# A change to a kernel

A Trainium2 kernel in raw Bass. Each change is traced through the code before it is run; then its result is given, and at the end why.

## The inputs

From the reference program:

~~~python
D_MODEL = 1024
BATCH = 1
SEQ = 256
DEPTH = 2
DEC_BATCH = 8
DEC_SEQ = 4
PAST_LEN = 2048
PAGE_SIZE = 128
N_MIXERS = 2
N_A_LAYERS = (DEPTH + 1) // 2
N_B_LAYERS = DEPTH // 2
D_RNN = D_MODEL
N_RG_BLOCKS = 16
RG_BLOCK = D_RNN // N_RG_BLOCKS
RG_CONV_W = 4
RG_C = 8.0
D_CONV = D_MODEL
CONF_CONV_W = 31
N_KEYS = 128
N_EXPERTS = N_KEYS * N_KEYS
N_RHEADS = 8
D_KEY = 256
D_HALF = D_KEY // 2
TOPK = 16
EXPERT_BLOCK = 128
EPS = 1e-6
kernel_name = 'hawk_conformer_peer_hybrid_step'
~~~

The reference program's inputs, by name, type and shape:

~~~text
x_prompt: float32 [1, 256, 1024]
x_sample: float32 [8, 4, 1024]
state_rglru_h: float32 [1, 8, 1024]
state_rglru_conv: float32 [1, 8, 3, 1024]
state_conformer_conv: float32 [1, 8, 30, 1024]
norm_mix: float32 [2, 1024]
norm_ffn: float32 [2, 1024]
norm_final: float32 [1024]
rg_w_in: float32 [1, 1024, 2048]
rg_conv_w: float32 [1, 4, 1024]
rg_conv_b: float32 [1, 1024]
rg_w_a: float32 [1, 16, 64, 64]
rg_b_a: float32 [1, 1024]
rg_w_i: float32 [1, 16, 64, 64]
rg_b_i: float32 [1, 1024]
rg_lambda: float32 [1, 1024]
rg_w_out: float32 [1, 1024, 1024]
cf_w_pw1: float32 [1, 1024, 2048]
cf_b_pw1: float32 [1, 2048]
cf_dw_w: float32 [1, 31, 1024]
cf_dw_b: float32 [1, 1024]
cf_ln_g: float32 [1, 1024]
cf_ln_b: float32 [1, 1024]
cf_w_pw2: float32 [1, 1024, 1024]
cf_b_pw2: float32 [1, 1024]
peer_w_q: float32 [2, 1024, 2048]
peer_sub_keys: float32 [2, 8, 2, 128, 128]
peer_u: float32 [2, 16384, 1024]
peer_v: float32 [2, 16384, 1024]
~~~

## The kernel

This version passes the check below. Parts that the changes do not touch are left out, as marked.

~~~python
from contextlib import ExitStack
import concourse.bass as bass
from concourse import mybir
ALU = mybir.AluOpType
ACT = mybir.ActivationFunctionType
AX_X = mybir.AxisListType.X
F32 = mybir.dt.float32
F32R = mybir.dt.float32r
BF16 = mybir.dt.bfloat16
U32 = mybir.dt.uint32
P = 128
D = 1024
CH = D // P
TP = 256
NSEQ, SL = 8, 4
# ... lines 16 to 22 stand in the diff
EPS = 1e-6
RG_C = 8.0
LOWEST = -3.0e38
DEPTH = 2
SLOTS = 4
LEAD = 3
HT = 64
HS = 36
BLOCKS = ((0, HS), (HS, HT), (HT, HT + HS), (HT + HS, 2 * HT))
IN0, IN_N = 0, 16
OUT0, OUT_N = 16, 8
Q0, Q_N = 24, 16
UA0 = 40
STREAM_V = ((104, 1), (136, 3), (232, 1), (264, 1))
def layer_slabs():
# ... lines 38 to 43 left out
    for part in parts:
        lo, hi = BLOCKS[part[1]]
        if part[0] == "U":
            slabs += [("U", 136 + 3 * ((e - HT) // 2) + 1 + e % 2, e) for e in range(lo, hi)]
        else:
            start, stride = STREAM_V[2 * (lo // HT) + part[2]]
            slabs += [("V", start + stride * ((e % HT) // 2), e, part[3]) for e in range(lo, hi, 2)]
    return slabs
LAYER = layer_slabs()
SLABS = len(LAYER)
TOTAL = DEPTH * SLABS
PASSES = 5
PASS_HALF = (0, 1, 0, 1, 0)
PASS_ENDS = [max(r for r, s in enumerate(LAYER) if s[0] == "V" and s[3] == p) for p in range(PASSES)]
PASS_STARTS = [min(r for r, s in enumerate(LAYER) if s[0] == "V" and s[3] == p) for p in range(PASSES)]
V_AT = [r for r, s in enumerate(LAYER) if s[0] == "V"]
# ... lines 60 to 67 stand in the diff
GATES = sum(GCH)
ROUTED = 76
def gate_schedule():
    at = []
    for b in range(4):
# ... lines 73 to 80 left out
        for c in range(GCH[b]):
            while done <= total * c / GCH[b] and r < last:
                r += 1
                done += room[r - first]
# ... lines 85 to 91 stand in the diff
SQ_ACT = {0: 4, 1: 12, 2: 16, 5: 24, 6: 32, 7: 36}
SQ_DVE = {0: 4, 2: 5, 7: 6}
SRC_LRU, SRC_MIX, SRC_FFN, SRC_FINAL = 0, 2 * CH, (CH, 3 * CH), 4 * CH
PIVOT = 4
PUB_MIX, PUB_OUT, PUB_RAW, PUB_FFN = (0, 4), (1, 5), (2, 6), (3, 7)
READS = 2 * (CH - 1)
# ... lines 98 to 103 stand in the diff
COLS, _n = {}, 0
for _name, _w in (("norm_mix", 16), ("norm_ffn", 16), ("norm_final", 8), ("rg_conv_w", 32),
                  ("rg_conv_b", 8), ("rg_b_a", 8), ("rg_b_i", 8), ("rg_lambda", 8),
                  ("cf_b_pw1", 16), ("cf_dw_w", CF_W * 8), ("cf_dw_b", 8), ("cf_ln_g", 8),
                  ("cf_ln_b", 8), ("cf_b_pw2", 8), ("state_h", 64), ("state_conv", 192)):
    COLS[_name] = _n
    _n += _w
NCOL = _n
EXT = TP + RG_W - 1 + NSEQ * (SL + RG_W - 1)
EXT_S = TP + RG_W - 1
ZEXT = TP + CF_W - 1 + NSEQ * (SL + CF_W - 1)
ZEXT_S = TP + CF_W - 1
ZROW = SL + CF_W - 1
def build(nc, x0, stream, cols_d, keys_d, blocks_d, cstate_d, y_d, h_d, rgc_d, cfp_d, cfs_d):
    with ExitStack() as ctx:
        def sb(name, shape, dt=F32):
            return ctx.enter_context(nc.sbuf_tensor(name, shape, dt))
        def sem(name):
            return ctx.enter_context(nc.semaphore(name))
# ... lines 123 to 132 left out
        cols = sb("cols", [P, NCOL])
        decay = sb("decay", [P, 2, CH])
        iota = sb("iota", [P, KEYS])
        ident = sb("ident", [P, P])
        ones = sb("ones", [P, P])
        rstd = sb("rstd", [P, T])
# ... lines 139 to 144 left out
        flat = hidden[:, :, :].rearrange("p a t -> p (a t)")
        def view(base, lo, *dims):
            n = 1
            for d in dims:
                n *= d
            v = base[:, lo:lo + n]
            names = "abcd"[:len(dims)]
            if len(dims) > 1:
                v = v.rearrange(f"p ({' '.join(names)}) -> p {' '.join(names)}",
                                **dict(zip(names, dims)))
            return v
        CT = CH * T
        gate = view(flat, 0, CH, T)
        xc = view(flat, CT, CH, T)
        r_h = view(flat, 2 * CT, CH, T)
        i_g = view(flat, 3 * CT, CH, T)
        a_g = view(flat, 4 * CT, CH, T)
# ... lines 162 to 173 stand in the diff
        scores = [view(flat, SCORE_SLOT * T + u * GROUPS * KEYS, (GROUPS, GROUPS, 4)[u], KEYS) for u in range(3)]
        top_v = [view(flat, TOP_SLOT * T + u * GROUPS * TOPK, (GROUPS, GROUPS, 4)[u], TOPK) for u in range(3)]
        top_i = [view(flat, TOP_SLOT * T + TOPS + u * GROUPS * TOPK, (GROUPS, GROUPS, 4)[u], TOPK).bitcast(U32)
                 for u in range(3)]
        A, B, C, E = 0, 2304, 4352, 6400
        work_f = work[:, :]
        work_b = work[:, :].bitcast(BF16)
        sq = view(work_f, A, CH, T)
# ... lines 182 to 188 stand in the diff
        best = [view(work_f, E, h, TOPK) for h in (HEADS, HEADS, 2)]
        pos = [view(work_f, E + 128, h, TOPK).bitcast(U32) for h in (HEADS, HEADS, 2)]
        pos_ab = [view(work_f, E + 256, 2, h, TOPK).bitcast(U32) for h in (HEADS, HEADS, 2)]
        pos_f = [view(work_b, 2 * (E + 512), h, 2, TOPK) for h in (HEADS, HEADS, 2)]
        top_f = [view(work_b, 2 * (E + 640), 2 * h, TOPK, 2) for h in (HEADS, HEADS, 2)]
        hot = [view(work_b, 2 * C, 2 * h, TOPK, TOPK) for h in (HEADS, HEADS, 2)]
        iota_rep = view(work_b, 2 * (E + 896), KEYS, 2)
        picks_b = view(work_b, 2 * (E + 1024), 2, T)
        gate_terms = view(work_b, 2 * (E + 1312), TERMS, T)
        iota_a = view(work_b, 2 * (E + 1744), TOPK, TOPK)
        def onehot_views(b, buf):
            base, tok, n = 2 * (C, B)[buf], GTOK[b], BLOCKS[b][1] - BLOCKS[b][0]
            j = view(work_b, base, tok // 2, KEYS, 2)
            mask = view(work_b, base + tok * KEYS, tok // 2, n, 2)
# ... lines 203 to 218 left out
        slab_used = sem("slab_used")
# ... lines 220 to 222 left out
        loaded = sem("loaded")
        loaded_l = sem("loaded_l")
        consts_ready = sem("consts_ready")
        x_updated = sem("x_updated")
# ... lines 227 to 232 stand in the diff
        act_hi_ready = sem("act_hi_ready")
        act_lo_ready = sem("act_lo_ready")
        act_read = sem("act_read")
# ... lines 236 to 242 left out
        decay_exp = sem("decay_exp")
        decay_ready = sem("decay_ready")
        lru_act = sem("lru_act")
        lru_dve = sem("lru_dve")
# ... lines 247 to 255 left out
        expanded = sem("expanded")
        gated = sem("gated")
        g_hi_ready = sem("g_hi_ready")
# ... lines 259 to 264 stand in the diff
        side_ready = sem("side_ready")
        cv_ready = sem("cv_ready")
# ... lines 267 to 275 left out
        def per_token(v, shape):
            return v.rearrange("p (a two) -> p a two", two=2).unsqueeze(2).to_broadcast(shape)
# ... lines 278 to 287 left out
        def block_of(r):
            e = LAYER[r][2]
            return 2 * (e // HT) + (e % HT >= HS)
        @block.sync
        def _(sp):
            for n in range(TOTAL):
# ... lines 294 to 298 left out
                if n == 0:
                    sp.dma_start(cols[:, :], cols_d).then_inc(loaded, 16)
                if n == 1:
                    for half in range(2):
                        h4 = slice(4 * half, 4 * half + 4)
                        sp.dma_start(x[:, h4, :], x0[:, h4, :]).then_inc(x_in[half], 16)
                if n == SLOTS - 1:
                    sp.wait_ge(consts_ready, 3)
# ... lines 307 to 311 left out
            for c in range(CH):
                sp.wait_ge(src_ready, SRC_FINAL + c + 1)
                sp.dma_start(y_d[:, c, :], sq[:, c, :]).then_inc(stored, 16)
# ... lines 315 to 317 left out
        def _(pool):
            nc.gpsimd.memset(ones[:, :], 1.0).then_inc(consts_ready, 1)
            nc.gpsimd.memset(ident[:, :], 0.0).then_inc(consts_ready, 1)
            nc.gpsimd.memset(blocks, 0.0).then_inc(consts_ready, 1)
            nc.gpsimd.iota(iota[:, :], pattern=[[1, KEYS]], base=0, channel_multiplier=0,
                           allow_small_or_imprecise_dtypes=True).then_inc(consts_ready, 1)
            pool.wait_ge(consts_ready, 4)
# ... lines 325 to 336 stand in the diff
                for k in range(SIDE_TAPS):
                    if c:
                        act.wait_ge(tap_added, SIDE_TAPS * (c - 1) + k + 1)
                    nc.scalar.activation(diag[:, k, :], ident[:, :], ACT.Copy,
                                         scale=col("cf_dw_w", k * CH + c)).then_inc(diag_ready, 1)
            def side_taps(c):
# ... lines 343 to 345 left out
                for s in range(2):
                    k = SIDE_TAPS + s
                    w, src = col("cf_dw_w", k * CH + c), z_ext[:, c, k:k + TP]
                    if s:
                        ins = nc.scalar.activation(cv_side[:, c % 2, s, :], src, ACT.Copy, scale=w)
                    else:
                        ins = nc.scalar.activation(cv_side[:, c % 2, s, :], src, ACT.Identity, scale=w,
                                                   bias=col("cf_dw_b", c))
                ins.then_inc(side_ready, 1)
            def store_state(n):
                if n == 0:
                    act.wait_ge(evacuated[1], USES + USE_Q)
                    act.dma_start(cfp_d, z_ext[:, :, ZEXT_S - (CF_W - 1):ZEXT_S]).then_inc(stored, 16)
                elif n <= CH:
                    c = n - 1
                    act.dma_start(cfs_d[:, c], z_ext[:, c, ZEXT_S:ZEXT].rearrange(
                        "p (s w) -> p s w", s=NSEQ)[:, :, SL:]).then_inc(stored, 16)
            def split(n):
# ... lines 364 to 367 left out
                if n >= SLOTS:
                    act.wait_ge(slab_used, n - SLOTS + 1)
                nc.scalar.copy(w_hi[:, m, :], land[:, m, :]).then_inc(w_hi_ready, 1)
            def square(c, x_count):
                act.wait_ge(x_updated, x_count)
                nc.scalar.activation(sq[:, c, :], x[:, c, :], ACT.Square).then_inc(sq_act, 1)
            def root(n):
                act.wait_ge(summed, n + 1)
                nc.scalar.activation(rstd[:, :], ps[:, NORM, 0:T], ACT.Sqrt, bias=EPS,
                                     scale=1.0 / D).then_inc(std_ready, 1)
            def raw_hi(c, name, c0):
                nc.scalar.activation(act_hi[:, c, :], x[:, c, :], ACT.Copy,
                                     scale=col(name, c0 + c)).then_inc(act_hi_ready, 1)
            def publish(ready, base):
                for c in range(CH):
                    act.wait_ge(ready, base + c + 1)
                    nc.scalar.copy(act_hi[:, c, :], sq[:, c, :]).then_inc(act_hi_ready, 1)
            def layer(L):
                base = L * SLABS
                use = L * USES
                def used(r):
                    act.wait_ge(slab_used, base + r + 1)
# ... lines 390 to 394 left out
                else:
                    act.wait_ge(loaded, 16)
                    for c in range(CH):
                        if c % 4 == 0:
                            act.wait_ge(x_in[c // 4], 16)
# ... lines 400 to 406 stand in the diff
                        if n == 0:
                            root(SUM_MIX[0])
                        if n < CH:
# ... lines 410 to 414 left out
                            nc.scalar.activation(xc[:, c, 0:TP], ext[:, c, 0:TP], ACT.Identity, bias=b, scale=w)
                            nc.scalar.activation(
                                xc[:, c, TP:T].rearrange("p (s w) -> p s w", s=NSEQ),
                                ext[:, c, EXT_S:EXT].rearrange("p (s w) -> p s w", s=NSEQ)[:, :, 0:SL],
                                ACT.Identity, bias=b, scale=w).then_inc(tap_first, 1)
                        if 4 <= n < 4 + CH:
                            k = n - 4
                            for m, (dst, bias) in enumerate(((r_h, "rg_b_a"), (i_g, "rg_b_i"))):
                                act.wait_ge(block_done, 2 * k + m + 1)
                                nc.scalar.activation(dst[:, k, :], ps[:, gate_bank(2 * k + m), 0:T], ACT.Sigmoid,
                                                     bias=col(bias, k)).then_inc(block_read, 1)
                        if 5 <= n < 5 + CH:
# ... lines 427 to 430 left out
                            nc.scalar.activation(u_g[:, k, :], r_h[:, k, :], ACT.Tanh,
                                                 scale=decay[:, 1, k:k + 1]).then_inc(lru_act, 1)
                        if n in (12, 13):
# ... lines 434 to 443 stand in the diff
                        part = gate[:, 4 * half:4 * half + 4, :]
                        nc.scalar.activation(part, part, ACT.Gelu_apprx_tanh).then_inc(gelu_ready, 1)
                    publish(src_ready, SRC_LRU)
                else:
                    for n in range(IN_N):
                        split(base + IN0 + n + LEAD)
# ... lines 450 to 452 left out
                        used(IN0 + n)
# ... lines 454 to 456 left out
                        nc.scalar.activation(glu_gate[:, c % 2, :], ps[:, LIN, 0:T], ACT.Sigmoid,
                                             bias=col("cf_b_pw1", CH + c)).then_inc(evacuated[0], 1)
                        if c == CH - 1:
                            act.wait_ge(summed, SUM_PIVOT + 1)
                            nc.scalar.activation(pivot, ps[:, ACC, 0:T], ACT.Copy,
                                                 scale=1.0 / (PIVOT * P)).then_inc(std_ready, 1)
# ... lines 463 to 465 left out
                    for c in range(CH):
                        act.wait_ge(centred, c + 1)
                        nc.scalar.activation(sq_cf[:, c, :], cv[:, c, :], ACT.Square).then_inc(sq_act, 1)
                    act.wait_ge(summed, SUM_MEAN + 1)
                    nc.scalar.activation(mean, ps[:, ACC, 0:T], ACT.Copy,
                                         scale=1.0 / D).then_inc(std_ready, 1)
                    act.wait_ge(var_ready, 1)
                    nc.scalar.activation(rstd[:, :], var, ACT.Sqrt, bias=EPS).then_inc(std_ready, 1)
                    for c in range(CH):
                        act.wait_ge(scaled, c + 1)
                        nc.scalar.activation(sq[:, c, :], cv[:, c, :], ACT.Silu,
                                             bias=col("cf_ln_b", c),
                                             scale=col("cf_ln_g", c)).then_inc(silu_ready, 1)
                        act.wait_ge(silu_ready, c + 1)
                        nc.scalar.copy(act_hi[:, c, :], sq[:, c, :]).then_inc(act_hi_ready, 1)
# ... lines 481 to 500 left out
                for n in range(Q_N):
# ... lines 502 to 504 left out
                    if n == RAW - 1:
                        for c in range(CH):
# ... lines 507 to 511 left out
                            nc.scalar.copy(act_hi[:, c, :], sq[:, c, :]).then_inc(act_hi_ready, 1)
# ... lines 513 to 526 left out
                for r in range(UA0, SLABS):
                    kind = LAYER[r][0]
                    if r + 1 < SLABS and LAYER[r + 1][0] == "V":
                        v, b = V_INDEX[r + 1], block_of(r + 1)
                        ring = 2 * (v % 2)
                        if v >= 2:
                            act.wait_ge(slab_used, base + V_AT[v - 2] + 1)
                        elif L:
                            act.wait_ge(slab_used, base)
# ... lines 536 to 550 left out
                    for u in range(3):
                        if r == EXP_AT[u]:
                            act.wait_ge(best_ready, 3 * L + u + 1)
                            powers = picks_tok[:, u, 2, :] if u < 2 else picks_smp[:, 2, :]
                            nc.scalar.activation(powers, powers, ACT.Exp).then_inc(exp_ready, 1)
                    if kind == "U":
# ... lines 557 to 562 left out
                        if e >= HT:
                            freed = max(V_INDEX[q] for q in V_AT if LAYER[q][2] == (e - HT) // 2 * 2)
                            act.wait_ge(g_lo_ready, PAIRS * L + freed + 1)
# ... lines 566 to 576 stand in the diff
                square(c, X_ALL * DEPTH - 3 + c)
            root(SUM_FINAL)
        @block.tensor
        def _(pe):
            def column_sum(src, ready, count, bank, chunks=CH):
                for c in range(chunks):
                    pe.wait_ge(ready, count + c + 1)
                    mm = nc.tensor.matmul(ps[:, bank, 0:T], ones[:, :], src[:, c, :],
                                          start=(c == 0), stop=(c == chunks - 1))
                mm.then_inc(summed, 1)
            def sum_chunk(c, start, stop):
                return nc.tensor.matmul(ps[:, NORM, 0:T], ones[:, :], sq[:, c, :], start=start, stop=stop)
            def late_sum(n, early):
# ... lines 590 to 593 left out
                else:
                    for c in range(4):
                        pe.wait_ge(sq_act, SQ_ACT[n] - 3 + c)
# ... lines 597 to 602 left out
            def linear(n, bank, read, count, published=None, reads=False):
# ... lines 604 to 614 left out
                mm.then_inc(slab_used, 1)
            def v_slab(L, r):
# ... lines 617 to 626 left out
                if first or last:
# ... lines 628 to 634 left out
                    mm.then_inc(slab_used, 1)
                else:
# ... lines 637 to 639 left out
                    mm.then_inc(slab_used, 1)
# ... lines 641 to 652 left out
            def conv_taps(c):
# ... lines 654 to 656 left out
                for k in range(SIDE_TAPS):
                    pe.wait_ge(diag_ready, SIDE_TAPS * c + k + 1)
                    nc.tensor.matmul(ps[:, NORM + c % 2, 0:TP], diag[:, k, :], z_ext[:, c, k:k + TP],
                                     start=(k == 0), stop=(k == SIDE_TAPS - 1)).then_inc(tap_added, 1)
# ... lines 661 to 670 left out
            def first_out(L):
                base = L * SLABS + OUT0
# ... lines 673 to 677 left out
                for c in range(CH):
                    pe.wait_ge(act_lo_ready, PUB_OUT[L] * CH + c + 1)
                    for n in range(3):
                        mm = three_terms(ps[:, out_bank(n), 0:T], slice(c * P, c * P + P), (base + n) % SLOTS,
                                         act_hi[:, c, :], act_lo[:, c, :], c == 0, c == CH - 1)
                        if c == CH - 1:
                            mm.then_inc(slab_used, 1)
            def score(L, b):
                if b == 0:
                    pe.wait_ge(loaded_l, 16 * (5, 7)[L])
                if b < 2:
                    pe.wait_ge(raw_read, L * RAW + (4, RAW)[b])
                if b:
                    for k in range(2):
                        pe.wait_ge(evacuated[k], L * USES + USE_Q + 2 * b + 2 - RAW // 2)
# ... lines 693 to 705 left out
            def turn_picks(L, u):
                pe.wait_ge(consts_ready, 5)
# ... lines 708 to 713 left out
            def layer(L):
                base = L * SLABS
# ... lines 716 to 718 left out
                for n in range(IN_N):
# ... lines 720 to 726 left out
                    if L == 0 and n == 1:
                        for c in range(CH):
                            pe.wait_ge((sq_act, sq_dve)[c // 4], c % 4 + 1)
# ... lines 730 to 739 left out
                if L == 1:
                    for c in range(CH):
# ... lines 742 to 744 left out
                        mm = nc.tensor.matmul(ps[:, ACC, 0:T], ones[:, :], cv[:, c, :],
# ... lines 746 to 748 left out
                        pe.wait_ge(sq_act, SQ_ACT[SUM_VAR] - CH + c + 1)
                        mm = nc.tensor.matmul(ps[:, ACC + 1, 0:T], ones[:, :], sq_cf[:, c, :],
                                              start=(c == 0), stop=(c == CH - 1))
                    mm.then_inc(summed, 1)
                sums = SUM_FFN[L]
# ... lines 754 to 764 stand in the diff
                               PUB_RAW[L] if n == 0 else None)
                    elif n < RAW:
                        linear(base + Q0 + n, out_bank(n), raw_read, L * RAW + n - 2, None, n == RAW - 1)
                    elif n < RAW + 2:
                        linear(base + Q0 + n, n % 2, raw_read, L * RAW + n - 2, PUB_FFN[L] if n == RAW else None)
                    else:
# ... lines 771 to 776 stand in the diff
                chunk = 0
                for r in range(UA0, SLABS):
                    if LAYER[r][0] == "U":
                        i = U_INDEX[r]
                        linear(base + r, i % 2, evacuated[i % 2], use + USE_U + i // 2)
# ... lines 782 to 794 left out
            pe.wait_ge(consts_ready, 1)
# ... lines 796 to 799 left out
        def _(dve):
            steps = [0]
            V = nc.vector
            def did(ins):
                steps[0] += 1
                ins.then_inc(step, 1)
            def settle():
                dve.wait_ge(step, steps[0])
            def invert(n):
                dve.wait_ge(std_ready, n + 1)
                did(V.reciprocal(rstd[:, :], rstd[:, :]))
                settle()
            def raw_lo(c, name, c0, published):
                dve.wait_ge(act_hi_ready, published * CH + c + 1)
# ... lines 814 to 821 stand in the diff
            def publish(n, chunks=range(CH)):
                for c in chunks:
                    dve.wait_ge(act_hi_ready, n * CH + c + 1)
                    V.tensor_tensor(act_lo[:, c, :], sq[:, c, :], act_hi[:, c, :].bitcast(F32),
                                    ALU.subtract).then_inc(act_lo_ready, 1)
            def decay_columns():
                lam, s, e = col("rg_lambda", 0, CH), decay[:, 0, :], decay[:, 1, :]
                t = [view(work_f, E + CH * k, CH) for k in range(5)]
                did(V.tensor_scalar(t[0], lam, -1.0, None, ALU.mult))
                settle()
                did(V.tensor_tensor(t[1], lam, t[0], ALU.max))
                settle()
                V.tensor_scalar(s, t[1], -1.0, None, ALU.mult).then_inc(decay_exp, 1)
                dve.wait_ge(decay_exp, 2)
                did(V.tensor_scalar(t[1], e, 2.0, None, ALU.add))
                settle()
                did(V.reciprocal(t[2], t[1]))
                settle()
                did(V.tensor_tensor(t[1], e, t[2], ALU.mult))
                settle()
                did(V.tensor_tensor(t[2], t[1], t[1], ALU.mult))
                settle()
                did(V.tensor_scalar(t[3], t[2], 1.0 / 19, None, ALU.mult))
                for odd in range(17, 1, -2):
                    settle()
                    did(V.scalar_tensor_tensor(out=t[3], in0=t[3], scalar=1.0 / odd, in1=t[2],
                                               op0=ALU.add, op1=ALU.mult))
                settle()
                did(V.scalar_tensor_tensor(out=t[4], in0=t[3], scalar=1.0, in1=t[1],
                                           op0=ALU.add, op1=ALU.mult))
                did(V.tensor_scalar(t[2], t[0], 0.0, None, ALU.max))
                settle()
                did(V.scalar_tensor_tensor(out=t[3], in0=t[4], scalar=2.0, in1=t[2],
                                           op0=ALU.mult, op1=ALU.add))
                settle()
                did(V.tensor_scalar(decay[:, 0, :], t[3], -RG_C, None, ALU.mult))
                V.tensor_scalar(decay[:, 1, :], t[3], RG_C, None, ALU.mult).then_inc(decay_ready, 1)
            def seqs(v):
                return v.rearrange("p (s w) -> p s w", s=NSEQ)
            def rg_mixer():
                def evacuate(n):
                    c, out = n % CH, ps[:, out_bank(n), 0:T]
                    dve.wait_ge(slab_used, IN0 + n + 1)
# ... lines 865 to 868 left out
                    else:
                        ins = V.tensor_tensor(gate[:, c, :], out, rstd[:, :], ALU.mult)
                    ins.then_inc(evacuated[n % 2], 1)
                def conv(c):
                    dve.wait_ge(tap_first, c + 1)
                    for k in range(1, RG_W):
                        w = col("rg_conv_w", k * CH + c)
                        did(V.scalar_tensor_tensor(out=xc[:, c, 0:TP], in0=ext[:, c, k:k + TP], scalar=w,
                                                   in1=xc[:, c, 0:TP], op0=ALU.mult, op1=ALU.add))
                        ins = V.scalar_tensor_tensor(
                            out=seqs(xc[:, c, TP:T]), in0=seqs(ext[:, c, EXT_S:EXT])[:, :, k:k + SL], scalar=w,
                            in1=seqs(xc[:, c, TP:T]), op0=ALU.mult, op1=ALU.add)
                        if k == RG_W - 1:
                            ins.then_inc(conv_done, 1)
# ... lines 883 to 889 stand in the diff
                    evacuate(n)
                    if 1 <= n <= CH:
                        conv(n - 1)
                    if 5 <= n < 5 + CH:
# ... lines 894 to 896 left out
                        did(V.tensor_tensor(i_g[:, c, :], i_g[:, c, :], xc[:, c, :], ALU.mult))
                evacuate(IN_N - 1)
                V.tensor_copy(rg_last[:, :, 0, :], ext[:, :, TP:EXT_S]).then_inc(states_ready, 1)
# ... lines 900 to 916 stand in the diff
                u_first = u_g[:, :, TP:T].rearrange("p c (s w) -> p c s w", s=NSEQ)[:, :, :, 0]
                for half in range(2):
                    h4 = slice(4 * half, 4 * half + 4)
                    did(V.tensor_tensor(carry[:, h4, :], a_first[:, h4, :], h0[:, h4, :], ALU.mult))
                    dve.wait_ge(lru_act, 2 * CH + half + 1)
                    did(V.tensor_tensor(u_g[:, h4, :], u_g[:, h4, :], i_g[:, h4, :], ALU.mult))
                    settle()
                    did(V.tensor_tensor(u_first[:, h4, :], u_first[:, h4, :], carry[:, h4, :], ALU.add))
                    did(V.memset(a_first[:, h4, :], 0.0))
                    did(V.memset(a_g[:, h4, 0:1], 0.0))
                    settle()
                    did(V.tensor_tensor_scan(r_h[:, h4, :].rearrange("p c t -> p (c t)"),
# ... lines 929 to 934 stand in the diff
                        V.tensor_tensor(sq[:, c, :], r_h[:, c, :], gate[:, c, :],
                                        ALU.mult).then_inc(src_ready, 1)
                    publish(PUB_OUT[0], range(4 * half, 4 * half + 4))
                V.tensor_copy(h_last[:, :, 0:1], r_h[:, :, TP - 1:TP]).then_inc(states_ready, 1)
                V.tensor_copy(h_last[:, :, 1:],
                              r_h[:, :, TP:T].rearrange("p c (s w) -> p c s w", s=NSEQ)[:, :, :, SL - 1]
                              ).then_inc(states_ready, 1)
            def conformer():
                def glu(c):
                    dve.wait_ge(slab_used, SLABS + IN0 + 2 * c + 2)
                    dve.wait_ge(evacuated[0], USES + USE_IN + c + 1)
                    b = col("cf_b_pw1", c)
                    V.scalar_tensor_tensor(out=z_ext[:, c, CF_W - 1:ZEXT_S], in0=ps[:, LIN + 1, 0:TP],
                                           scalar=b, in1=glu_gate[:, c % 2, 0:TP],
                                           op0=ALU.add, op1=ALU.mult).then_inc(glu_ready, 1)
                    V.scalar_tensor_tensor(
                        out=seqs(z_ext[:, c, ZEXT_S:ZEXT])[:, :, CF_W - 1:],
                        in0=seqs(ps[:, LIN + 1, TP:T]), scalar=b, in1=seqs(glu_gate[:, c % 2, TP:T]),
                        op0=ALU.add, op1=ALU.mult).then_inc(evacuated[1], 1)
                def tap(c, k, dst, add):
                    return V.scalar_tensor_tensor(out=dst, in0=z_ext[:, c, k:k + TP],
                                                  scalar=col("cf_dw_w", k * CH + c), in1=add,
                                                  op0=ALU.mult, op1=ALU.add)
# ... lines 958 to 969 stand in the diff
                    side = range(SIDE_TAPS + 2, SIDE_TAPS + 8)
                    for k in side:
                        dst = (first, second)[k % 2]
                        if k - side[0] >= 2:
                            dve.wait_ge(step, steps[0] - 1)
# ... lines 975 to 981 stand in the diff
                    tap(c, k, cv[:, c, 0:TP], ps[:, NORM + c % 2, 0:TP]).then_inc(taps_read, 1)
                    did(V.tensor_tensor(first, first, second, ALU.add))
                    did(V.tensor_scalar(cv[:, c, TP:T], cv[:, c, TP:T], col("cf_dw_b", c), None, ALU.add))
                    dve.wait_ge(taps_read, c + 1)
                    for k in range(k + 1, CF_W):
                        dst = (first, cv[:, c, 0:TP])[k % 2]
# ... lines 988 to 990 left out
                    V.tensor_tensor(cv[:, c, 0:TP], cv[:, c, 0:TP], first, ALU.add).then_inc(cv_ready, 1)
                def centre(c):
                    dve.wait_ge(std_ready, SUM_PIVOT + 1)
                    dve.wait_ge(cv_ready, c + 1)
# ... lines 995 to 1003 stand in the diff
                    if c > PIVOT:
                        for k in range(3 * (c - PIVOT - 1), min(3 * (c - PIVOT), c + 1)):
                            centre(k)
                dve.wait_ge(std_ready, SUM_MEAN + 1)
                did(V.tensor_tensor(var, mean, mean, ALU.mult))
                settle()
                dve.wait_ge(summed, SUM_VAR + 1)
                V.scalar_tensor_tensor(out=var, in0=ps[:, ACC + 1, 0:T], scalar=1.0 / D, in1=var,
                                       op0=ALU.mult, op1=ALU.subtract).then_inc(var_ready, 1)
                def level(c):
                    did(V.tensor_tensor(cv[:, c, :], cv[:, c, :], mean, ALU.subtract))
# ... lines 1015 to 1017 left out
                invert(SUM_VAR)
                for c in range(CH):
                    V.tensor_tensor(cv[:, c, :], cv[:, c, :], rstd[:, :], ALU.mult).then_inc(scaled, 1)
                    if c + 2 < CH:
                        level(c + 2)
                    if c >= 2:
                        publish(PUB_OUT[1], range(c - 2, c - 1))
                    settle()
# ... lines 1026 to 1035 stand in the diff
                if n >= TOTAL or BY_POOL[n]:
                    return
                k = n % SLOTS
                dve.wait_ge(w_hi_ready, n + 1)
                V.tensor_tensor(w_lo[:, k, :], land[:, k, :], w_hi[:, k, :].bitcast(F32),
                                ALU.subtract).then_inc(lo_by_dve, 1)
# ... lines 1042 to 1060 left out
            def second_level(L, u, next_lo):
                H = cand[u].shape[1]
# ... lines 1063 to 1101 left out
                V.tensor_tensor(out[:, 2, :].rearrange("p (h k) -> p h k", h=H), bs,
                                bs[:, :, 0:1].to_broadcast([P, H, TOPK]), ALU.subtract).then_inc(best_ready, 1)
# ... lines 1104 to 1114 left out
                shape = [P, 2 * H, TOPK, TOPK]
# ... lines 1116 to 1133 left out
            def soften(L, u):
                H = cand[u].shape[1]
# ... lines 1136 to 1142 left out
                V.tensor_tensor(gates, gates, total.unsqueeze(2).to_broadcast([P, H, TOPK]),
                                ALU.mult).then_inc(picks_ready, 1)
            def onehots(L, b, c):
# ... lines 1146 to 1151 left out
                for out, keys_of, kind, n in ((mask, iota_rep[:, lo:hi, :], 0, hi - lo), (j, iota_rep, 1, KEYS)):
                    shape = [P, GTOK[b] // 2, n, 2]
# ... lines 1154 to 1156 left out
                shape = [P, GTOK[b] // 2, hi - lo, 2]
# ... lines 1158 to 1160 left out
            def apply(L, b, c):
# ... lines 1162 to 1168 left out
                V.tensor_tensor(tok, ps[:, GBANK + g % 2, 0:GTOK[b] * (hi - lo)].rearrange(
                    "p (t i) -> p i t", t=GTOK[b]), tok, ALU.mult).then_inc(gated, 1)
            def add_acc(L, p):
                for c in range(4):
                    if c < 3:
                        dve.wait_ge(acc_done, 3 * (PASSES * L + p) + c + 1)
                    else:
                        dve.wait_ge(slab_used, SLABS * L + PASS_ENDS[p] + 1)
                    dst = x[:, 4 * PASS_HALF[p] + c, :]
                    V.tensor_tensor(dst, ps[:, ACC + c, 0:T], dst, ALU.add).then_inc(x_updated, 1)
            def peer(L):
                base = L * SLABS
                def raw_q(n):
# ... lines 1182 to 1191 stand in the diff
                lo_next, skipped = [base + POOL_END], [0]
                def next_lo():
                    split_lo(lo_next[0])
# ... lines 1195 to 1229 left out
                for r in range(first, SLABS):
# ... lines 1231 to 1241 left out
                    split_lo(base + r + LEAD)
# ... lines 1243 to 1247 left out
                        add_acc(L, PASS_ENDS.index(r))
                    if r == SLABS - 6:
                        dve.wait_ge(x_updated, X_ALL * L + X_OUT + 16)
# ... lines 1251 to 1257 stand in the diff
            for c in range(4, CH):
                V.tensor_tensor(sq[:, c, :], x[:, c, :], x[:, c, :], ALU.mult).then_inc(sq_dve, 1)
            did(V.memset(ext[:, :, 0:RG_W - 1], 0.0))
            state = col("state_conv", 0, 192).rearrange("p (c s k) -> p c s k", c=CH, s=NSEQ)
            for c in range(CH):
                ins = V.tensor_copy(seqs(ext[:, c, EXT_S:EXT])[:, :, 0:RG_W - 1], state[:, c, :, :])
                if c < CH - 1:
# ... lines 1265 to 1270 stand in the diff
            rg_mixer()
            add_projection(0)
            peer(0)
            did(V.memset(z_ext[:, :, 0:CF_W - 1], 0.0))
            invert(SUM_MIX[1])
            normed("norm_mix", CH)
            publish(PUB_MIX[1])
            dve.wait_ge(loaded_l, 16 * 7)
            for c in range(CH):
                did(V.tensor_copy(seqs(z_ext[:, c, ZEXT_S:ZEXT])[:, :, 0:CF_W - 1], cstate[:, c, :, :]))
# ... lines 1281 to 1342 left out
~~~

## The check

Each version is built for the chip and then run in the instruction-level simulator with its race detector on. The run must end, and the outputs must be finite and agree with the reference within bounds. A version can fail by a data race, a semaphore race, a deadlock, NaN or inf, wrong values, a read of memory that it has not written, or a refusal by the build. The simulator fills memory that was never written with NaN and refuses most reads of bytes that still belong to an earlier tile.

## Change 1, to the kernel above

~~~diff
--- before.py
+++ after.py
@@ -16,7 +16,7 @@
 TS = NSEQ * SL
 T = TP + TS
 RG_W, CF_W = 4, 31
-SIDE_TAPS = 15
+SIDE_TAPS = 14
 HEADS, KEYS, TOPK = 8, 128, 16
 GROUPS = 2 * HEADS
 PICKS = HEADS * TOPK
@@ -60,8 +60,9 @@
 V_INDEX = {r: i for i, r in enumerate(V_AT)}
 U_INDEX = {r: i for i, r in enumerate(r for r, s in enumerate(LAYER) if s[0] == "U")}
 PAIRS = len(V_INDEX)
+RAW = 6
 POOL_END = 46
-BY_POOL = [n % SLABS < POOL_END and not LEAD <= n % SLABS < OUT0 + 3 for n in range(TOTAL)]
+BY_POOL = [n % SLABS < POOL_END and not LEAD <= n % SLABS < Q0 + RAW + LEAD for n in range(TOTAL)]
 GTOK = (12, 16, 12, 16)
 GCH = [T // t for t in GTOK]
 GATE0 = [sum(GCH[:b]) for b in range(4)]
@@ -85,7 +86,6 @@
             at.append(r)
     return at
 ONEHOTS_AT = gate_schedule()
-RAW = 6
 USE_IN, USE_Q, USE_U, USES = 0, 8, 8 + (Q_N - RAW) // 2, 8 + (Q_N - RAW) // 2 + 64
 X_OUT, X_ALL = 8, 8 + 4 * PASSES
 SUM_MIX, SUM_FFN, SUM_PIVOT, SUM_MEAN, SUM_VAR, SUM_FINAL = (0, 2), (1, 6), 3, 4, 5, 7
@@ -98,6 +98,7 @@
 CF_STORES = 1 + CH
 TERMS = 3
 SCORED = 9
+ADDED = 5
 TURN_AT = (72, 74)
 EXP_AT = (54, 67, 73)
 PICKS_AT = (73, 75)
@@ -162,12 +163,14 @@
         u_g = view(flat, 5 * CT, CH, T)
         ext = view(flat, 6 * CT, CH, EXT)
         z_ext = view(flat, 0, CH, ZEXT)
-        cv = view(flat, CH * ZEXT, CH, T)
-        sq_cf = view(flat, CH * ZEXT + CT, CH, T)
-        glu_gate = view(flat, CH * ZEXT + 2 * CT, 2, T)
-        pivot = view(flat, CH * ZEXT + 2 * CT + 2 * T, T)
-        mean = view(flat, CH * ZEXT + 2 * CT + 3 * T, T)
-        var = view(flat, CH * ZEXT + 2 * CT + 4 * T, T)
+        wide_w = view(flat, CH * ZEXT, CH, SL, ZROW)
+        CV0 = CH * ZEXT + CH * SL * ZROW
+        cv = view(flat, CV0, CH, T)
+        sq_cf = view(flat, CV0 + CT, CH, T)
+        glu_gate = view(flat, CV0 + 2 * CT, 2, T)
+        pivot = view(flat, CV0 + 2 * CT + 2 * T, T)
+        mean = view(flat, CV0 + 2 * CT + 3 * T, T)
+        var = view(flat, CV0 + 2 * CT + 4 * T, T)
         Q_SLOT, TOP_SLOT, SCORE_SLOT = 16, 44, 48
         q_t = view(flat, Q_SLOT * T, GROUPS, T)
         TOPS = (2 * GROUPS + 4) * TOPK
@@ -182,7 +185,7 @@
         keys = view(work_f, B, GROUPS, KEYS)
         blocks = view(work_f, C, 2, CH, P)
         cstate = view(work_f, C, CH, NSEQ, CF_W - 1)
-        conv_prod = view(work_f, E, NSEQ, SL, CF_W)
+        conv_prod = view(work_f, E, NSEQ, SL, ZROW)
         diag = view(work_f, A, SIDE_TAPS, P)
         cv_side = view(work_f, C, 2, 2, TP)
         cand = [view(work_f, A, h, TOPK * TOPK) for h in (HEADS, HEADS, 2)]
@@ -227,6 +230,8 @@
         sq_act = sem("sq_act")
         sq_dve = sem("sq_dve")
         summed = sem("summed")
+        sq_added = sem("sq_added")
+        table_ready = sem("table_ready")
         std_ready = sem("std_ready")
         src_ready = sem("src_ready")
         silu_ready = sem("silu_ready")
@@ -259,6 +264,7 @@
         g_lo_ready = sem("g_lo_ready")
         step = sem("step")
         glu_ready = sem("glu_ready")
+        wide_ready = sem("wide_ready")
         diag_ready = sem("diag_ready")
         tap_added = sem("tap_added")
         taps_read = sem("taps_read")
@@ -325,12 +331,22 @@
             nc.gpsimd.affine_select(out=ident[:, :], in_=ident[:, :], compare_op=ALU.not_equal,
                                     fill=1.0, base=0, pattern=[[-1, P]],
                                     channel_multiplier=1).then_inc(consts_ready, 1)
+            def wide_weights():
+                pool.wait_ge(slab_used, max(r for r in V_AT if block_of(r) == 2) + 1)
+                pool.wait_ge(loaded, 16)
+                nc.gpsimd.memset(wide_w, 0.0).then_inc(wide_ready, 1)
+                pool.wait_ge(wide_ready, 1)
+                taps = cols[:, COLS["cf_dw_w"]:COLS["cf_dw_w"] + CF_W * CH].rearrange("p (k c) -> p c k", c=CH)
+                for t in range(SL):
+                    nc.gpsimd.tensor_copy(wide_w[:, :, t, t:t + CF_W], taps).then_inc(wide_ready, 1)
             for n in range(TOTAL):
                 if BY_POOL[n]:
                     k = n % SLOTS
                     pool.wait_ge(w_hi_ready, n + 1)
                     nc.gpsimd.tensor_tensor(w_lo[:, k, :], land[:, k, :], w_hi[:, k, :].bitcast(F32),
                                             ALU.subtract).then_inc(lo_by_pool, 1)
+                if n == POOL_END - 1:
+                    wide_weights()
         @block.scalar
         def _(act):
             def tap_diagonals(c):
@@ -400,7 +416,13 @@
                         raw_hi(c, "norm_mix", 0)
                     for c in range(4):
                         nc.scalar.activation(sq[:, c, :], x[:, c, :], ACT.Square).then_inc(sq_act, 1)
+                    act.wait_ge(decay_exp, 1)
+                    nc.scalar.activation(decay[:, 1, :], decay[:, 0, :], ACT.Exp).then_inc(decay_exp, 1)
+                    act.wait_ge(consts_ready, 1)
+                    nc.scalar.activation(rstd[:, 0:1], ones[:, 0:1], ACT.Sqrt, bias=EPS,
+                                         scale=1.0 / D).then_inc(table_ready, 1)
                     split(2)
+                    act.wait_ge(table_ready, 1)
                 if L == 0:
                     for n in range(IN_N):
                         split(base + IN0 + n + LEAD)
@@ -434,10 +456,11 @@
                             for k in range(4 * (n - 12), 4 * (n - 12) + 4):
                                 nc.scalar.activation(a_g[:, k, :], r_h[:, k, :], ACT.Exp,
                                                      scale=decay[:, 0, k:k + 1]).then_inc(lru_act, 1)
-                        if n in (14, 15):
-                            act.wait_ge(lru_dve, n - 13)
-                            part = u_g[:, 4 * (n - 14):4 * (n - 14) + 4, :]
-                            nc.scalar.activation(part, part, ACT.Sqrt).then_inc(lru_act, 1)
+                        if n == 14:
+                            for half in range(2):
+                                act.wait_ge(lru_dve, half + 1)
+                                part = u_g[:, 4 * half:4 * half + 4, :]
+                                nc.scalar.activation(part, part, ACT.Sqrt).then_inc(lru_act, 1)
                     for k in range(2):
                         act.wait_ge(evacuated[k], use + USE_Q)
                     for half in range(2):
@@ -566,11 +589,7 @@
                         nc.scalar.activation(hidden[:, e % HT, :], ps[:, LIN + U_INDEX[r] % 2, 0:T],
                                              ACT.Gelu_apprx_tanh).then_inc(evacuated[U_INDEX[r] % 2], 1)
             split(0)
-            act.wait_ge(decay_exp, 1)
-            nc.scalar.activation(decay[:, 1, :], decay[:, 0, :], ACT.Exp).then_inc(decay_exp, 1)
             split(1)
-            act.wait_ge(consts_ready, 1)
-            nc.scalar.activation(rstd[:, 0:1], ones[:, 0:1], ACT.Sqrt, bias=EPS, scale=1.0 / D)
             layer(0)
             layer(1)
             for c in range(4):
@@ -754,11 +773,8 @@
                 first_out(L)
                 for n in range(3, OUT_N):
                     linear(base + OUT0 + n, out_bank(n), x_updated, L * X_ALL + n - 2, None, n == OUT_N - 1)
-                    pe.wait_ge(sq_act, SQ_ACT[sums] - CH + n - 2)
-                    sum_chunk(n - 3, n == 3, False)
-                for c in range(CH - 3, CH - 1):
-                    pe.wait_ge(sq_act, SQ_ACT[sums] - CH + c + 1)
-                    sum_chunk(c, False, False)
+                pe.wait_ge(sq_added, ADDED * (L + 1))
+                sum_chunk(0, True, False)
                 for n in range(Q_N):
                     if n < 3:
                         linear(base + Q0 + n, out_bank(n), x_updated, L * X_ALL + X_OUT - (n == 0),
@@ -771,6 +787,7 @@
                         linear(base + Q0 + n, n % 2, evacuated[n % 2], use + USE_Q + (n - RAW) // 2)
                     if n == 0:
                         pe.wait_ge(sq_act, SQ_ACT[sums])
+                        sum_chunk(CH - 2, False, False)
                         sum_chunk(CH - 1, False, True).then_inc(summed, 1)
                     if n and n % 4 == 0:
                         score(L, n // 4 - 1)
@@ -814,8 +831,8 @@
                 V.scalar_tensor_tensor(out=act_lo[:, c, :], in0=x[:, c, :], scalar=col(name, c0 + c),
                                        in1=act_hi[:, c, :].bitcast(F32), op0=ALU.mult,
                                        op1=ALU.subtract).then_inc(act_lo_ready, 1)
-            def normed(name, c0):
-                for c in range(CH):
+            def normed(name, c0, chunks=range(CH)):
+                for c in chunks:
                     V.scalar_tensor_tensor(out=sq[:, c, :], in0=x[:, c, :], scalar=col(name, c0 + c),
                                            in1=rstd[:, :], op0=ALU.mult,
                                            op1=ALU.mult).then_inc(src_ready, 1)
@@ -883,7 +900,18 @@
                         else:
                             did(ins)
                             settle()
+                tmp = r_h
+                def squares(half):
+                    h4 = slice(4 * half, 4 * half + 4)
+                    dve.wait_ge(lru_act, CH + 4 * (half + 1))
+                    did(V.tensor_tensor(tmp[:, h4, :], a_g[:, h4, :], a_g[:, h4, :], ALU.mult))
+                    settle()
+                    V.scalar_tensor_tensor(out=u_g[:, h4, :], in0=tmp[:, h4, :], scalar=1.0,
+                                           in1=u_g[:, h4, :], op0=ALU.add,
+                                           op1=ALU.mult).then_inc(lru_dve, 1)
                 for n in range(IN_N - 1):
+                    if n >= 13:
+                        squares(n - 13)
                     split_lo(IN0 + n + LEAD)
                     if n == 0:
                         invert(SUM_MIX[0])
@@ -900,17 +928,6 @@
                 for c in range(CH):
                     V.tensor_copy(rg_last[:, c, 1:, :],
                                   seqs(ext[:, c, EXT_S:EXT])[:, :, SL:]).then_inc(states_ready, 1)
-                tmp = r_h
-                for half in range(2):
-                    h4 = slice(4 * half, 4 * half + 4)
-                    if half:
-                        split_lo(OUT0 + 2)
-                    dve.wait_ge(lru_act, CH + 4 * (half + 1))
-                    did(V.tensor_tensor(tmp[:, h4, :], a_g[:, h4, :], a_g[:, h4, :], ALU.mult))
-                    settle()
-                    V.scalar_tensor_tensor(out=u_g[:, h4, :], in0=tmp[:, h4, :], scalar=1.0,
-                                           in1=u_g[:, h4, :], op0=ALU.add,
-                                           op1=ALU.mult).then_inc(lru_dve, 1)
                 h0 = col("state_h", 0, 64).rearrange("p (c s) -> p c s", c=CH)
                 carry = view(work_f, E, CH, NSEQ)
                 a_first = a_g[:, :, TP:T].rearrange("p c (s w) -> p c s w", s=NSEQ)[:, :, :, 0]
@@ -929,6 +946,8 @@
                                              a_g[:, h4, :].rearrange("p c t -> p (c t)"),
                                              u_g[:, h4, :].rearrange("p c t -> p (c t)"),
                                              0.0, ALU.mult, ALU.add))
+                    if half == 0:
+                        split_lo(OUT0 + 2)
                     dve.wait_ge(gelu_ready, half + 1)
                     settle()
                     for c in range(4 * half, 4 * half + 4):
@@ -958,12 +977,9 @@
                 def conv(c):
                     dve.wait_ge(glu_ready, c + 1)
                     dve.wait_ge(evacuated[1], USES + USE_IN + c + 1)
-                    wk = cols[:, COLS["cf_dw_w"]:COLS["cf_dw_w"] + CF_W * CH].rearrange(
-                        "p (k c) -> p c k", c=CH)[:, c, :]
-                    zs = z_ext[:, c, ZEXT_S:ZEXT]
-                    for t in range(SL):
-                        did(V.tensor_tensor(conv_prod[:, :, t, :], seqs(zs)[:, :, t:t + CF_W],
-                                            wk.unsqueeze(1).to_broadcast([P, NSEQ, CF_W]), ALU.mult))
+                    shape = [P, NSEQ, SL, ZROW]
+                    did(V.tensor_tensor(conv_prod, seqs(z_ext[:, c, ZEXT_S:ZEXT]).unsqueeze(2).to_broadcast(shape),
+                                        wide_w[:, c, :, :].unsqueeze(1).to_broadcast(shape), ALU.mult))
                     products = steps[0]
                     dve.wait_ge(side_ready, c + 1)
                     first, second = cv_side[:, c % 2, 0, :], cv_side[:, c % 2, 1, :]
@@ -975,7 +991,8 @@
                         did(tap(c, k, dst, dst))
                     dve.wait_ge(step, products)
                     did(V.tensor_reduce(seqs(cv[:, c, TP:T]), conv_prod, AX_X, ALU.add))
-                    split_lo(SLABS + IN0 + 2 * c + 3 + LEAD)
+                    if c < CH - 1:
+                        split_lo(SLABS + IN0 + 2 * c + 3 + LEAD)
                     dve.wait_ge(tap_added, SIDE_TAPS * (c + 1))
                     settle()
                     k = side[-1] + 1
@@ -995,9 +1012,11 @@
                     V.tensor_tensor(cv[:, c, :], cv[:, c, :], pivot, ALU.subtract).then_inc(centred, 1)
                 split_lo(SLABS + IN0 + LEAD)
                 split_lo(SLABS + IN0 + 1 + LEAD)
+                dve.wait_ge(wide_ready, 1 + SL)
                 glu(0)
                 for c in range(CH):
-                    split_lo(SLABS + IN0 + 2 * c + 2 + LEAD)
+                    if c < CH - 1:
+                        split_lo(SLABS + IN0 + 2 * c + 2 + LEAD)
                     if c < CH - 1:
                         glu(c + 1)
                     conv(c)
@@ -1026,10 +1045,17 @@
                 publish(PUB_OUT[1], range(CH - 2, CH))
             def add_projection(L):
                 for n in range(OUT_N):
+                    split_lo(L * SLABS + OUT0 + n + LEAD)
                     dve.wait_ge(slab_used, L * SLABS + OUT0 + n + 1)
                     bias = 0.0 if L == 0 else col("cf_b_pw2", n)
                     V.scalar_tensor_tensor(out=x[:, n, :], in0=ps[:, out_bank(n), 0:T], scalar=bias,
                                            in1=x[:, n, :], op0=ALU.add, op1=ALU.add).then_inc(x_updated, 1)
+                    if 2 <= n < 2 + ADDED:
+                        c = n - 1
+                        dve.wait_ge(sq_act, SQ_ACT[SUM_FFN[L]] - CH + c + 1)
+                        if ADDED * L + c > 1:
+                            dve.wait_ge(sq_added, ADDED * L + c - 1)
+                        V.tensor_tensor(sq[:, 0, :], sq[:, 0, :], sq[:, c, :], ALU.add).then_inc(sq_added, 1)
                     for c in (range(0, 5) if n == 6 else range(5, CH) if n == 7 else ()):
                         raw_lo(c, "norm_ffn", L * CH, PUB_RAW[L])
             def split_lo(n):
@@ -1182,10 +1208,14 @@
                     dve.wait_ge(slab_used, base + Q0 + n + 1)
                     V.tensor_tensor(q_t[:, n, :], ps[:, out_bank(n), 0:T], rstd[:, :],
                                     ALU.mult).then_inc(raw_read, 1)
-                invert(SUM_FFN[L])
                 for n in range(RAW):
+                    split_lo(base + Q0 + n + LEAD)
+                    if n == 0:
+                        invert(SUM_FFN[L])
                     if n == 2:
-                        normed("norm_ffn", L * CH)
+                        normed("norm_ffn", L * CH, range(0, 4))
+                    if n == 3:
+                        normed("norm_ffn", L * CH, range(4, CH))
                     if n == RAW - 1:
                         publish(PUB_FFN[L])
                     raw_q(n)
@@ -1251,7 +1281,6 @@
                         V.tensor_tensor(sq[:, 4:8, :], x[:, 4:8, :], x[:, 4:8, :], ALU.mult).then_inc(sq_dve, 1)
                 assert made == applied == GATES
             dve.wait_ge(loaded, 16)
-            decay_columns()
             for c in range(CH):
                 raw_lo(c, "norm_mix", 0, PUB_MIX[0])
             dve.wait_ge(x_in[1], 16)
@@ -1265,6 +1294,7 @@
                     did(ins)
                 else:
                     ins.then_inc(prefix_ready, 1)
+            decay_columns()
             dve.wait_ge(consts_ready, 5)
             did(V.tensor_copy(iota_a, iota[:, 0:TOPK].unsqueeze(2).to_broadcast([P, TOPK, TOPK])))
             settle()
~~~

### Trace

Step 1. The hunks in order.
- SIDE_TAPS 15 to 14: resizes `diag`, moves the split of conformer taps.
- RAW moves up; BY_POOL hands slabs 3..32 of each layer to DVE (before: 3..18).
- ADDED = 5.
- `wide_w` is placed in `flat` after `z_ext`; cv, sq_cf, glu_gate, pivot, mean and var move up by CH*SL*ZROW.
- `conv_prod` last dim goes from 31 to ZROW = 34.
- Semaphores sq_added, table_ready, wide_ready.
- Pool: `wide_weights()` after slab POOL_END-1 = 45.
- ACT: decay Exp and Sqrt warm-up move into layer 0; the u_g Sqrt halves both move to n == 14.
- PE: six NORM chunk sums become chunk 0 after sq_added, then chunks 6 and 7.
- DVE: `normed` takes chunks; `squares` moves into the rg_mixer loop; split_lo moves; one product replaces four; the wide_ready wait; adds in add_projection; decay_columns moves later.

Step 2. Tap counts. The side range is SIDE_TAPS+2..SIDE_TAPS+7, now 16..21; ACT takes 14 and 15; PE takes 0..13; k = 22 adds the PSUM; 23..30 remain. That totals 14+2+6+1+8 = 31. Parity: `(first, second)[k % 2]` with 16 gives first, 17 second; previously 17 gave second first. The guard `step, steps[0] - 1` at k-side[0] >= 2 is parity independent. Tap 22 writes cv, and `(first, cv)[k % 2]` over 23..30 starts with cv at 23; before, k = 23 wrote cv and 24 wrote first. Now tap 23 reads cv written by tap 22, after `dve.wait_ge(taps_read, c + 1)`, which closes it. Does the 24th tap see `first + second`? That `did(...)` precedes a `did` of cv bias and tap 23; the lines 988 to 990 hold the waits and are left out. If they hold `wait_ge(step, steps[0] - 1)` before each tap: before tap 23, steps covers first-add and bias; steps-1 covers the first-add. Before tap 24 (first), steps-1 includes bias and so the first-add. Under the old code, tap 24 was the first one and so needed the first-add as well. The order is no worse now. The final sum settles presumably in line 990, also unseen.

Step 3. Space. T = 256+32 = 288. ZEXT = 256+30+8*34 = 558. CH*ZEXT = 4464, wide_w = 8*4*34 = 1088, CV0 = 5552. CT = 2304. var ends at 5552+4608+5*288 = 11600 floats. `hidden` has HT = 64 slots or more, 64*288 = 18432 floats. It fits. conv_prod is 8*4*34 = 1088 floats at E = 6400, ending at 7488. E-area views reach E+1744+128 = 8272, so it is inside work. diag shrinks to 14*128 = 1792, below B.

Step 4. wide_w's life. It occupies floats 4464..5552, hidden slots 15.5 to 19.3. Those slots are written in peer(0) by GELU for e%HT = 15..19, and q_t starts at slot 16, also in layer 0. Pool runs `wide_weights` once n == 45, layer 0 only, after `slab_used` reaches max V rank with block_of 2, plus 1. Block 2 is e in 64..99, so e%64 in 0..35, the second-half use of hidden slots 0..35. Are all V reads of slots 15..19 done by then? Each slot is read by V slabs in several passes of half 0 and half 1; a V slab of block 2 is the last use of those slots, since second-half experts overwrite the first half after `freed`. Block 2's last V rank therefore postdates block 0's reads, as the act wait on `g_lo_ready` for `freed` orders the overwrite. So slots 0..35 are dead after that rank. slab_used is incremented by V slabs with `mm.then_inc(slab_used, 1)`, and PE completes matmuls in order. Do the expert hidden values go through another form read later by ACT or DVE? PE consumes the gated g_hi/g_lo; DVE's apply and ACT read hidden before PE, and g production precedes the V matmul. That closes it for layer 0.
Who else reads floats 4464..5552 later in layer 0? q_t is 16..32 slots, consumed by scores before GELU overwrites; scores at slot 48 and top at slot 44 are beyond. And what of the rg views, such as `xc`, at 2304..4608 and r_h 4608? Those precede.

Step 5. Does Pool deadlock there? Pool waits for slab_used at a late rank of layer 0, at program position after n = 45. Next Pool job is n = 76*... SLABS = 16+8+16+ 128 U minus..., where streams reach 328; the next n with BY_POOL is SLABS+0..SLABS+2. While n in 46..SLABS-1 goes to DVE, nothing of Pool's is needed. Block 2's last V rank is below SLABS. Slab SLABS+0 needs landing LEAD early: PE at rank SLABS needs w_lo of it. Pool waits only on rank <= SLABS-1 used, which needs no SLABS slab. Does the ACT split(SLABS) earlier block? `split(SLABS)` does not wait on a Pool result still to come: slab SLABS-4, whose slot it takes, is DVE's. SP refills land slots after w_lo of n-SLOTS perhaps: the land slot of SLABS+0 is refilled by SLABS+4, needing lo. No cycle, since the wide wait's rank needs no slab from SLABS on. If block 2's last V is rank r, slabs to r+1 only have to land; land of r+3 reuses slots of r-1, DVE's.

Step 6. ZROW indices: `wide_w[:, :, t, t:t + CF_W]` for t = 3 covers 3..33 of 34. `taps` is [P, CH, 31], source and destination both [P,8,31]. Product sum over 34 columns of z row gives out t = sum_k z[t+k] w[k]. Right. Row beyond is z finite: seqs(z_ext tail) rows are 30 prefix + 4 from glu, all 34 written before conv by the state copy and glu, ordered by `evacuated[1]` and the start copies; the copies are `did`, followed by a glu with settle unseen, but the old code read the same columns for t = 3 (3..33) and t = 0 (0..30), so all 34 were already read. AP dims: [P,8,4,34] is three free dims with a stride 0; in1 is stride 0 over 8, then 34, 1, merging (4,34). in0 has 34,0,1. Free dims three: conv_prod merged or not, the tensor_tensor layout `s3s3d3_tt` carries three-D patterns. Three free dims plus partition: pattern counts may be per 3 free dims. The old `tensor_reduce` in0 already had [P, 8,4,31] with three free dims, and `hot`-type ops with [P, 2H, TOPK, TOPK] broadcasts are tensor_tensor-shaped as well. Legal.

Step 7. conv_prod race: the single product for c+1 overwrites conv_prod while the reduce for c may still read. The reduce is followed by `settle()` before tap 22, so it is done. The reduce waits `step, products`: now products counts the one did. Fine. Readers of E area before: var and mean live in flat, so none.

Step 8. z_ext for wide_w versus cstate: cstate at work C; cv_side also at C. cstate copies precede taps by old order. Does `sq` (A..2304) overlap diag? As before.

Step 9. Who writes flat 4464..5552 in layer 1 before peer(1)? z_ext ends at 4464. cv begins 5552. Later GELU in peer(1) overwrites slots 15..19 after convs; q_t slots 16.. are written by raw_q after the projection, long after DVE's last wide read in program order; DVE writes q_t itself after publish and settles. GELU on ACT follows evacuations. Ordered.
Earlier cv at 4464: now cv's own new end, var at 11600 is slot 40.3. Block 3 V reads concern slots 36..63! Slots 36..40 hold block 3's hidden data (e%64 = 36..63). Sq_cf ends 5552+4608 = 10160 = slot 35.3; glu_gate 10160..10736 is slots 35.3..37.3; pivot 37.3..38.3. Old: glu_gate 9072 = slot 31.5. ACT writes glu_gate in layer 1 after `used(IN0+n)`, i.e. slab_used SLABS+..., hence after all layer-0 V slabs. Closed. DVE's first z_ext memset after peer(0): slots 0..15, same as before.

Step 10. Pool and `cols`: the wait `loaded, 16` sees one DMA increment. wide_ready: memset 1, then 4 copies giving 5; the DVE waits 1+SL = 5. Pool copies t = 0..3 touch disjoint rows. Same cores own the same partitions; the memset wait is there.

Step 11. DVE order of split_lo. BY_POOL false for 3..32. Each DVE slab must be split exactly once, in order, since lo_by_dve is a counter. Q0+RAW+LEAD = 24+6+3 = 33. rg_mixer: loop n = 0..14 gives 3..17; `split_lo(OUT0 + 2)` = 18 after the half 0 scan. add_projection(0): n = 0..7 gives 19..26. peer: n = 0..5 gives base+27..32. Pool 33..45, DVE from POOL_END = 46. Complete. Conformer: SLABS+3, +4, then per c: 2c+5 and 2c+6 for c < 7, last 17 and 18. Then 2c+5 with c = 7 would be 19, 20, now skipped and done by add_projection(1) from 19. Complete.Step 12. The same chain on the waits. rg_mixer: ACT at n == 14 waits `lru_dve` 1 and 2; DVE issues squares(0) at n = 13 and squares(1) at n = 14, on lru_act 12 and 16, which ACT gives at its n = 12 and 13. No cycle. squares(0) overwrites r_h[0:4] after 8 Tanh and 4 Exp have completed. In peer, `split_lo(27+n)` needs slab 23+n used, while PE slab 24+n needs at most raw_read n-2 (4 at n = 5, behind `score(L, 0)`), so DVE is never its own blocker. The ACT order in lines 481 to 500 is left out.

Step 13. The norm sum. At n = 2..6, c = 1..5; sq_act for L = 0 is 4+c+1, so c = 1 waits 6, and x_updated 2 was raised at n = 1. Each add after the first waits on the previous sq_added. PE waits 5 or 10, then adds chunks 0, 6, 7 with one start and one stop: all eight squares once. `normed` overwrites sq only after `invert`, behind that sum.

Step 14. Startup. ACT waits decay_exp 1 after its raw_hi and squares, all that the printed DVE lines before decay_columns need; table_ready orders the rstd warm-up before `root`.

Step 15. No fault was found. The riskiest access is Pool's memset of `wide_w` over live hidden slots 15 to 19; `pool.wait_ge(slab_used, max(...) + 1)` closes it. The remaining doubt is ACT's unseen split order against the new split_lo in add_projection. The forecast is a pass.

Verdict before the run: it passes the check (chance of passing: 77 in 100).

### Result

The version passed the check. It also gave the right result on a Trainium2 chip.

## Why change 1 passed

A near version deadlocked:

~~~text
DeadlockException: Deadlock detected!
simulate(): machine quiescent with 46 timeline(s) still parked — deadlock:
  core 0 I-1316: parked on SemWait { wait: SyncWait { sync_type: semaphore, id: 104, ant_name: Some("w_hi_ready"), wait_mode: sem_ge_imm, wait_value: Some(330), wait_reg: None }, receive_overhead_ns: 35 }
  core 0 I-17436: parked on SemWait { wait: SyncWait { sync_type: semaphore, id: 160, ant_name: Some("centred"), wait_mode: sem_ge_imm, wait_value: Some(7), wait_reg: None }, receive_overhead_ns: 29 }
[cut]
~~~

From that version to this one:

~~~diff
--- before.py
+++ after.py
@@ -992,5 +992,6 @@
                     dve.wait_ge(step, products)
                     did(V.tensor_reduce(seqs(cv[:, c, TP:T]), conv_prod, AX_X, ALU.add))
-                    split_lo(SLABS + IN0 + 2 * c + 3 + LEAD)
+                    if c < CH - 1:
+                        split_lo(SLABS + IN0 + 2 * c + 3 + LEAD)
                     dve.wait_ge(tap_added, SIDE_TAPS * (c + 1))
                     settle()
@@ -1015,5 +1016,6 @@
                 glu(0)
                 for c in range(CH):
-                    split_lo(SLABS + IN0 + 2 * c + 2 + LEAD)
+                    if c < CH - 1:
+                        split_lo(SLABS + IN0 + 2 * c + 2 + LEAD)
                     if c < CH - 1:
                         glu(c + 1)
~~~

The riskiest place is the split order of layer 1. `BY_POOL` now leaves slabs 3 to 32 of each layer to DVE, so `split_lo(SLABS+19)` and `split_lo(SLABS+20)` no longer return early. ACT's printed conformer loop splits `base + IN0 + n + LEAD`, at most SLABS+18, before `act.wait_ge(centred, c + 1)`.

In the near version, trip c = 7 of the DVE loop first calls `split_lo(SLABS + IN0 + 2 * c + 2 + LEAD)`, which is SLABS+19. Only later does it run `centre(6)` and `centre(7)`. ACT is parked on `centred` at 7 and, by the printed lines, has not split slab SLABS+19, so each waits for the other. `if c < CH - 1:` removes both calls at c = 7, and `add_projection(1)` makes them from SLABS+19 on.

The message shows the `centred` 7 park. The layout gives SLABS = 296, so the `w_hi_ready` 330 park is likely Pool at SLABS+33, a bystander; DVE's own wait, for 316, is likely in the cut part. In the starting kernel, `BY_POOL` covered slabs 19 and 20 and `split_lo` returned. That ACT and DVE run their instructions in order is stated by the Trainium skill's page "PSUM — Partial Sum Buffer": the ScalarE and VectorE queues are strict FIFO.

The trace in hindsight. The forecast was right. Step 11 decided it: it counted the DVE splits and found the c = 7 calls "now skipped", but only so that each slab is split once. It did not test them against ACT's `centred` wait, the cycle the near version hit. Step 5 is false in "streams reach 328": the last V start is 264 with stride 1 over 32 pairs, so the last index is 295. Step 7 is false in "so none": `best`, `iota_rep` and `picks_b` also lie in the E area and serve layer 0, and `conv_prod`, which now ends at E+1088 (before: E+992), newly overlaps `picks_b` at E+1024; the pass shows no race there. Step 2 rested on the unseen lines before the last taps. Step 12 left ACT's order in unseen lines, and step 15 kept that as a doubt; the pass settles it for this version in the simulator, and the stated chip run gave the right result.

To carry over. When slab splits move from one engine to another, check at each newly active `split_lo` call whether the engine that raises `w_hi_ready` must first wait for something the caller gives only after that call.
